# A transformer layer with pooled mixing, differential attention and a convolutional feed-forward

A Trainium2 kernel in Tile, and a series of changes to it. Each change is traced through the code, then its result is given.

The first loop takes blocks `b` from -1 to 15: `norm_block` normalises and transposes, `qkv_block` projects head 0, `u_block` and `u_transpose` fill `uT`, and `pool_block` generators, stepped by `advance`, turn each `uT` into the pooled half of `mix_d`. Four heads of attention follow; `drive` and `weave` interleave the code of `scores`, `values`, the next head's `project` and, beside the last head, `out_first`. The second half of the output projection and a feed-forward in two token halves end the kernel. Most matmul operands are split into a high and a low F32R part, and `mm3` adds three products in PSUM. SBUF pools stand on a left and a right stack, each tag has a fixed number of slots, and the framework derives all waits from the tiles that each instruction reads and writes.

## The inputs

The reference program's inputs, by name, type and shape:

~~~text
x: float32 [1, 2048, 1024]
meta_tokens: float32 [16, 1024]
norm_mix_g: float32 [1, 1024]
w_in: float32 [1, 1024, 2048]
w_pool: float32 [1, 4, 128, 128]
b_pool: float32 [1, 4, 128]
pool_scale: float32 [1, 512]
q_norm_g: float32 [1, 64]
k_norm_g: float32 [1, 64]
lambda_q1: float32 [1, 64]
lambda_k1: float32 [1, 64]
lambda_q2: float32 [1, 64]
lambda_k2: float32 [1, 64]
subln_g: float32 [1, 128]
w_out: float32 [1, 1024, 1024]
norm_ffn_g: float32 [1, 1024]
w_up: float32 [1, 1024, 5632]
conv_w: float32 [1, 3, 5632]
conv_b: float32 [1, 5632]
w_down: float32 [1, 2816, 1024]
~~~

## The kernel

This version passes the check below.

~~~python
from contextlib import ExitStack
import concourse.bass as bass
import concourse.tile as tile
from concourse import mybir
from concourse.masks import make_identity
from concourse._compat import with_exitstack
F32 = mybir.dt.float32
F32R = mybir.dt.float32r
BF16 = mybir.dt.bfloat16
AF = mybir.ActivationFunctionType
ALU = mybir.AluOpType
AX = mybir.AxisListType
PSUM = bass.MemoryType.PSUM
P = 128
D = 1024
KC = D // P
NX = 2048
NM = 16
L = NX + NM
NB = NX // P
H = 4
DH = 64
FF = 2816
NF = FF // P
EPS = 1e-6
WINDOWS = (2, 4, 8, 16)
LAM_INIT = 0.2
NEG = -1.0e30
P1_BUFS = 4
P2_BUFS = 2
AT_BUFS = 3
PV_LAG = 1
LEAD = 0.85
LEAD3 = 0.9
GROUPS = (0, 1, 2, 3)
@with_exitstack
def layer_kernel(
    ctx: ExitStack,
    tc: tile.TileContext,
    x, meta, norm_mix_g, w_in, w_pool, b_pool, pool_scale, q_norm_g, k_norm_g,
    lq1, lk1, lq2, lk2, subln_g, w_out, norm_ffn_g, w_up, conv_w, conv_b, w_down, out,
):
    nc = tc.nc
    nc.scalar.preload_act_table_set("natural_log_exp_and_others")
    x2 = x[0]
    out2 = out[0]
    nT_d = tc.dram_tile([2, KC, P, L], F32, name="nT_d")
    qk_d = [tc.dram_tile([2, 2, P, L], F32, name=f"qk_d{h}") for h in range(H)]
    v_d = [tc.dram_tile([L, 2, P], F32, name=f"v_d{h}") for h in range(H)]
    mix_d = tc.dram_tile([2, 2, 4, P, L], F32, name="mix_d")
    n2_d = tc.dram_tile([KC, P, L], F32, name="n2_d")
    h1_d = tc.dram_tile([L, D], F32, name="h1_d")
    h2_d = tc.dram_tile([NX, D], F32, name="h2_d")
    const = ctx.enter_context(tc.tile_pool(name="const", bufs=1))
    ident = const.tile([P, P], F32, name="ident")
    make_identity(nc, ident)
    ident_bf = const.tile([P, P], BF16, name="ident_bf")
    nc.vector.tensor_copy(ident_bf, ident)
    mask_f = const.tile([P, P], F32, name="mask_f")
    nc.gpsimd.memset(mask_f, 0.0)
    nc.gpsimd.affine_select(
        out=mask_f, in_=mask_f, pattern=[[-1, P]], compare_op=ALU.is_ge,
        fill=NEG, base=0, channel_multiplier=1,
    )
    mask_bf = const.tile([P, P], BF16, name="mask_bf")
    nc.vector.tensor_copy(mask_bf, mask_f)
    ones_m = const.tile([P, P], F32, name="ones_m")
    nc.vector.memset(ones_m, 1.0 / P)
    eps_t = const.tile([P, 1], F32, name="eps_t")
    nc.vector.memset(eps_t, EPS)
    qgain = const.tile([P, 1], F32, name="qgain")
    kgain = const.tile([P, 1], F32, name="kgain")
    for c in range(2):
        nc.sync.dma_start(qgain[c * DH:(c + 1) * DH, :], q_norm_g.rearrange("o d -> d o"))
        nc.sync.dma_start(kgain[c * DH:(c + 1) * DH, :], k_norm_g.rearrange("o d -> d o"))
    nc.vector.tensor_scalar(qgain, qgain, DH ** -0.5, None, ALU.mult)
    sub_g = const.tile([P, 1], F32, name="sub_g")
    nc.sync.dma_start(sub_g, subln_g.rearrange("o d -> d o"))
    nc.vector.tensor_scalar(sub_g, sub_g, 1.0 - LAM_INIT, None, ALU.mult)
    bp = const.tile([P, 4], F32, name="bp")
    nc.sync.dma_start(bp, b_pool[0].rearrange("g p -> p g"))
    psc = const.tile([P, 4], F32, name="psc")
    nc.sync.dma_start(psc, pool_scale[0].rearrange("(g p) -> p g", p=P))
    lamv = const.tile([P, 4, DH], F32, name="lamv")
    for i, t in enumerate((lq1, lk1, lq2, lk2)):
        nc.sync.dma_start(lamv[:, i, :], t[0].partition_broadcast(P))
    lamp = const.tile([P, 2, DH], F32, name="lamp")
    nc.vector.tensor_tensor(lamp, lamv[:, 0::2, :], lamv[:, 1::2, :], ALU.mult)
    lams = const.tile([P, 2], F32, name="lams")
    nc.vector.tensor_reduce(lams, lamp, AX.X, ALU.add)
    nc.scalar.activation(lams, lams, AF.Exp)
    lamrow = const.tile([P, 2], F32, name="lamrow")
    nc.vector.memset(lamrow[:, 0:1], 1.0)
    nc.vector.tensor_tensor(lamrow[:, 1:2], lams[:, 1:2], lams[:, 0:1], ALU.subtract)
    nc.vector.tensor_scalar(lamrow[:, 1:2], lamrow[:, 1:2], LAM_INIT, None, ALU.subtract)
    def rsqrt_small(pool, ms, shape, tag):
        rows = ms.shape[0]
        ln = pool.tile(shape, F32, name=f"{tag}_ln")[:rows]
        y = pool.tile(shape, F32, name=f"{tag}_y")[:rows]
        t = pool.tile(shape, F32, name=f"{tag}_t")[:rows]
        r = pool.tile(shape, F32, name=f"{tag}_r")[:rows]
        nc.scalar.activation(ln, ms, AF.Ln)
        nc.scalar.activation(y, ln, AF.Exp, scale=-0.5)
        nc.vector.scalar_tensor_tensor(t, y, -0.5, y, ALU.mult, ALU.mult)
        nc.vector.tensor_tensor(t, t, ms, ALU.mult)
        nc.vector.scalar_tensor_tensor(r, t, 1.5, y, ALU.add, ALU.mult)
        return r
    def rms_rows(pool, h, T, tag):
        ss = pool.tile([P, 1], F32, name=f"{tag}_ss")[:T]
        junk = pool.tile([P, D], BF16, name=f"{tag}_junk", bufs=1)[:T]
        nc.scalar.activation(junk, h, AF.Square, accum_out=ss)
        nc.vector.tensor_scalar(ss, ss, 1.0 / D, EPS, ALU.mult, ALU.add)
        return rsqrt_small(pool, ss, [P, 1], tag)
    def split(src, hi, lo):
        nc.scalar.copy(hi, src)
        nc.vector.tensor_tensor(lo, src, hi.bitcast(F32), ALU.subtract)
    def transpose_split(ps_pool, n, T, hi, lo):
        for half in range(2):
            pt = ps_pool.tile([P, 4, P], F32, name="pt")
            for j in range(4):
                kc = half * 4 + j
                nc.tensor.transpose(pt[:, j, :T], n[:T, kc * P:(kc + 1) * P], ident[:T, :T])
            split(pt[:, :, :T], hi[:, half * 4:half * 4 + 4, :T], lo[:, half * 4:half * 4 + 4, :T])
    def mm3(ps, pairs):
        n = len(pairs)
        for i, (a_hi, a_lo, b_hi, b_lo) in enumerate(pairs):
            nc.tensor.matmul(ps, a_hi, b_hi, start=(i == 0), stop=False)
            nc.tensor.matmul(ps, a_hi, b_lo, start=False, stop=False)
            nc.tensor.matmul(ps, a_lo, b_hi, start=False, stop=(i == n - 1))
    LEFT = dict(side="left", reuse_waits="tile")
    RIGHT = dict(side="right", reuse_waits="tile")
    kv = [tc.alloc_tile_pool(name="kv0", bufs=1, **RIGHT), None]
    wip = tc.alloc_tile_pool(name="wip", bufs=1, **RIGHT)
    inp = tc.alloc_tile_pool(name="inp", bufs=2, **RIGHT)
    nrm = tc.alloc_tile_pool(name="nrm", bufs=2, **RIGHT)
    sml = ctx.enter_context(tc.tile_pool(name="sml", bufs=3, **LEFT))
    def load_w(h):
        whi, wlo = [], []
        src = w_in[0, :, 512:2048].rearrange("k (a c) -> k a c", a=3)[:, :, h * P:(h + 1) * P]
        for kc in range(KC):
            raw = wip.tile([P, 3 * P], F32, name="wraw", bufs=2)
            hi = wip.tile([P, 3 * P], F32R, name=f"whi{kc}")
            lo = wip.tile([P, 3 * P], F32R, name=f"wlo{kc}")
            nc.sync.dma_start(raw.rearrange("p (a c) -> p a c", a=3), src[kc * P:(kc + 1) * P])
            split(raw, hi, lo)
            whi.append(hi)
            wlo.append(lo)
        return whi, wlo
    def block(b):
        return (NM, 0) if b < 0 else (P, NM + b * P)
    def norm_block(b, ptr, g_row):
        T, pos = block(b)
        h = nrm.tile([P, D], F32, name="h", bufs=3)
        nc.sync.dma_start(h[:T], meta if b < 0 else x2[b * P:(b + 1) * P, :])
        r = rms_rows(nrm, h[:T], T, "n1")
        n = nrm.tile([P, D], F32, name="n")
        nc.vector.scalar_tensor_tensor(n[:T], h[:T], r, g_row[:T], ALU.mult, ALU.mult)
        if b % 2:
            nT = inp.tile([P, 2, KC, P], F32R, name="nT")
        else:
            nT = nrm.tile([P, 2, KC, P], F32R, name="nTa")
        transpose_split(ptr, n, T, nT[:, 0], nT[:, 1])
        nc.sync.dma_start(
            nT_d[:, :, :, pos:pos + T].rearrange("a k p t -> p (a k) t"),
            nT[:, :, :, :T].rearrange("p a k t -> p (a k) t").bitcast(F32))
        return nT
    def qkv_block(h, b, nT, whi, wlo, ppm, ptr):
        T, pos = block(b)
        ps = ppm.tile([P, 512], F32, name="pm")
        mm3(ps[:T, :3 * P], [(nT[:, 0, kc, :T], nT[:, 1, kc, :T], whi[kc], wlo[kc]) for kc in range(KC)])
        sq = inp.tile([P, 2 * P], F32, name="sq", bufs=1)
        nc.scalar.activation(sq[:T], ps[:T, :2 * P], AF.Square)
        ss = sml.tile([P, 4], F32, name="ssq")[:T]
        nc.vector.tensor_reduce(ss, sq[:T].rearrange("p (a d) -> p a d", d=DH), AX.X, ALU.add)
        nc.vector.tensor_scalar(ss, ss, 1.0 / DH, EPS, ALU.mult, ALU.add)
        vt = inp.tile([P, 2, P], F32R, name="vt")
        split(ps[:T, 2 * P:3 * P], vt[:T, 0], vt[:T, 1])
        nc.sync.dma_start(v_d[h][pos:pos + T], vt[:T].bitcast(F32))
        r2 = rsqrt_small(sml, ss, [P, 4], "qk")
        qn = inp.tile([P, 2 * P], F32, name="qn")
        nc.vector.tensor_tensor(
            qn[:T].rearrange("p (a d) -> p a d", d=DH),
            ps[:T, :2 * P].rearrange("p (a d) -> p a d", d=DH),
            r2.unsqueeze(2).broadcast_to([T, 4, DH]),
            ALU.mult,
        )
        return qn
    def qk_store(h, b, qn, ptr):
        T, pos = block(b)
        pt = ptr.tile([P, 4, P], F32, name="pt")
        qT = inp.tile([P, 2, 2, P], F32R, name="qT")
        for g, gain in enumerate((qgain, kgain)):
            nc.tensor.transpose(pt[:, g, :T], qn[:T, g * P:(g + 1) * P], ident[:T, :T])
            nc.scalar.activation(qT[:, 0, g, :T], pt[:, g, :T], AF.Copy, scale=gain)
            nc.vector.scalar_tensor_tensor(
                qT[:, 1, g, :T], pt[:, g, :T], gain, qT[:, 0, g, :T].bitcast(F32),
                ALU.mult, ALU.subtract,
            )
        nc.sync.dma_start(
            qk_d[h][:, :, :, pos:pos + T].rearrange("a s p t -> p (a s) t"),
            qT[:, :, :, :T].rearrange("p a s t -> p (a s) t").bitcast(F32),
        )
    def alloc_kv(h):
        pool = kv[h % 2]
        ks = pool.tile([P, 2, L], F32R, name=f"ks{h % 2}")
        vs = pool.tile([P, NB, 2, P], F32R, name=f"vs{h % 2}")
        vm = pool.tile([NM, 2, P], F32R, name=f"vm{h % 2}")
        return ks, vs, vm
    def load_kv(h, part, tiles):
        ks, vs, vm = tiles
        t0, t1 = (0 if part == 0 else NM + part * 512), NM + (part + 1) * 512
        for a in range(2):
            nc.sync.dma_start(
                ks[a * DH:(a + 1) * DH, :, t0:t1].bitcast(F32),
                qk_d[h][a, 1, :, t0:t1].rearrange("(c d) t -> d c t", c=2),
            )
        if part == 0:
            nc.sync.dma_start(vm.bitcast(F32), v_d[h][0:NM])
        nc.sync.dma_start(
            vs[:, 4 * part:4 * part + 4].bitcast(F32),
            v_d[h][NM + part * 512:t1].rearrange("(b p) a e -> p b a e", p=P))
    class Mixer:
        def __init__(self, pool, groups, width, eng):
            self.pool, self.groups, self.width, self.G = pool, groups, NM + width, len(groups)
            self.eng = eng
            n, g0 = self.G, groups[0]
            self.whi, self.wlo = [], []
            for kc in range(KC):
                raw = pool.tile([P, n * P], F32, name="uraw")
                nc.sync.dma_start(raw, w_in[0, kc * P:(kc + 1) * P, g0 * P:(g0 + n) * P])
                hi = pool.tile([P, n * P], F32R, name=f"uhi{kc}", bufs=1)
                lo = pool.tile([P, n * P], F32R, name=f"ulo{kc}", bufs=1)
                split(raw, hi, lo)
                self.whi.append(hi)
                self.wlo.append(lo)
            praw = pool.tile([P, n, P], F32, name="praw", bufs=1)
            nc.sync.dma_start(praw, w_pool[0, g0:g0 + n].rearrange("g c d -> c g d"))
            self.phi = pool.tile([P, n, P], F32R, name="phi", bufs=1)
            self.plo = pool.tile([P, n, P], F32R, name="plo", bufs=1)
            split(praw, self.phi, self.plo)
            self.cnt = pool.tile([P, n, NM], F32, name="cnt", bufs=1)
            for t in range(NM):
                nc.gpsimd.memset(self.cnt[:, :, t:t + 1], 1.0 / (t + 1))
            for i, g in enumerate(groups):
                nc.gpsimd.memset(self.cnt[:, i, WINDOWS[g] - 1:], 1.0 / WINDOWS[g])
        def next_tile(self, prev, end):
            uT = self.pool.tile([P, self.G, self.width], F32, name="uT")
            if prev is None:
                nc.gpsimd.memset(uT[:, :, 0:NM], 0.0)
            else:
                nc.gpsimd.tensor_copy(uT[:, :, 0:NM], prev[:, :, end - NM:end])
            return uT
        def pool_block(self, first, i, uT, n, p0, ppm):
            g = self.groups[i]
            w = WINDOWS[g]
            end = NM + n
            s = uT[:, i]
            step = 1
            while step < w:
                s2 = self.pool.tile([P, self.width], F32, name="ps")
                self.eng.tensor_tensor(
                    s2[:, 2 * step - 1:end], s[:, 2 * step - 1:end], s[:, step - 1:end - step], ALU.add)
                s = s2
                step *= 2
            yield
            d = self.pool.tile([P, self.width], F32, name="pd")
            nc.vector.scalar_tensor_tensor(
                d[:, NM:end], s[:, NM:end], 1.0 / w, uT[:, i, NM:end], ALU.mult, ALU.subtract)
            if first:
                nc.vector.tensor_tensor(d[:, NM:2 * NM], s[:, NM:2 * NM], self.cnt[:, i], ALU.mult)
                nc.vector.tensor_tensor(d[:, NM:2 * NM], d[:, NM:2 * NM], uT[:, i, NM:2 * NM], ALU.subtract)
            dhl = self.pool.tile([P, 2, self.width], F32R, name="pdhl")
            nc.scalar.copy(dhl[:, 0, NM:end], d[:, NM:end])
            self.eng.tensor_tensor(dhl[:, 1, NM:end], d[:, NM:end], dhl[:, 0, NM:end].bitcast(F32), ALU.subtract)
            yield
            ps = ppm.tile([P, 512], F32, name="pm")[:, :n]
            mm3(ps, [(self.phi[:, i], self.plo[:, i], dhl[:, 0, NM:end], dhl[:, 1, NM:end])])
            y = self.pool.tile([P, self.width], F32, name="py")[:, :n]
            nc.vector.tensor_scalar(y, ps, bp[:, g:g + 1], psc[:, g:g + 1], ALU.add, ALU.mult)
            yh = self.pool.tile([P, 2, self.width], F32R, name="pyh")[:, :, :n]
            nc.scalar.copy(yh[:, 0], y)
            yield
            self.eng.tensor_tensor(yh[:, 1], y, yh[:, 0].bitcast(F32), ALU.subtract)
            nc.sync.dma_start(
                mix_d[0, :, g, :, p0:p0 + n].rearrange("a p t -> p a t"), yh.bitcast(F32))
    upl = tc.alloc_tile_pool(name="upl", bufs=2, **RIGHT)
    GT = 2 * P
    with tc.tile_pool(name="apm", bufs=4, space=PSUM, reuse_waits="tile") as ppm, \
            tc.tile_pool(name="aptr", bufs=4, space=PSUM, reuse_waits="tile") as ptr:
        g_row = nrm.tile([P, D], F32, name="g_row", bufs=1)
        nc.sync.dma_start(g_row, norm_mix_g[0].partition_broadcast(P))
        nTs = [norm_block(-1, ptr, g_row)]
        wcur = load_w(0)
        nTs.append(norm_block(0, ptr, g_row))
        mixer = Mixer(upl, GROUPS, NM + GT, nc.vector)
        NA = len(GROUPS)
        def u_block(b, nT):
            T, pos = block(b)
            ps = ppm.tile([P, 512], F32, name="pm")[:, :NA * P]
            mm3(ps[:T], [
                (nT[:, 0, kc, :T], nT[:, 1, kc, :T], mixer.whi[kc], mixer.wlo[kc]) for kc in range(KC)])
            un = upl.tile([P, NA * P], F32, name="un")
            nc.scalar.copy(un[:T], ps[:T])
            return un
        def u_transpose(b, un, uT):
            T, pos = block(b)
            pt = ptr.tile([P, 4, P], F32, name="pt")[:, :NA]
            for g in range(NA):
                nc.tensor.transpose(pt[:, g, :T], un[:T, g * P:(g + 1) * P], ident[:T, :T])
            off = NM if b < 0 else NM + (NM if b < 2 else 0) + (b % 2) * P
            nc.scalar.copy(uT[:, :, off:off + T], pt[:, :, :T])
        kv0 = alloc_kv(0)
        last = None
        uT = None
        todo = []
        def advance(n):
            for t in list(todo[:n]):
                if next(t, 0) == 0:
                    todo.remove(t)
        for b in range(-1, NB):
            nT = nTs.pop(0)
            qn = qkv_block(0, b, nT, *wcur, ppm, ptr)
            if b + 2 < NB:
                nTs.append(norm_block(b + 2, ptr, g_row))
            advance(4)
            un = u_block(b, nT)
            if last is not None:
                qk_store(0, *last, ptr)
            if b % 4 == 0 and b > 0:
                load_kv(0, b // 4 - 1, kv0)
            last = (b, qn)
            if b < 0 or (b % 2 == 0 and b > 0):
                uT = mixer.next_tile(uT, NM + GT + (NM if b == 2 else 0))
            advance(4)
            u_transpose(b, un, uT)
            if b >= 0 and b % 2 == 1:
                first = b == 1
                p0 = 0 if first else NM + (b - 1) * P
                for i in range(NA):
                    todo.append(mixer.pool_block(first, i, uT, GT + (NM if first else 0), p0, ppm))
        qk_store(0, *last, ptr)
        load_kv(0, 3, kv0)
        while todo:
            advance(4)
        wcur = load_w(1)
    upl.release()
    nrm.release()
    kv[1] = tc.alloc_tile_pool(name="kv1", bufs=1, **LEFT)
    ap = tc.alloc_tile_pool(name="ap", bufs=2, **LEFT)
    ptr = tc.alloc_tile_pool(name="aptr2", bufs=2, space=PSUM, reuse_waits="tile")
    ppm = tc.alloc_tile_pool(name="apm2", bufs=2, space=PSUM, reuse_waits="tile")
    pps = tc.alloc_tile_pool(name="aps", bufs=3, space=PSUM, reuse_waits="tile")
    ppo = tc.alloc_tile_pool(name="apo", bufs=1, space=PSUM, reuse_waits="tile")
    QP = 2 * P
    def subln(o_ps, N, stores):
        o = ap.tile([P, QP], F32, name="o")[:, :N]
        nc.scalar.copy(o, o_ps)
        sq = ap.tile([P, QP], F32, name="osq", bufs=1)[:, :N]
        nc.scalar.activation(sq, o, AF.Square)
        ms = ptr.tile([P, 512], F32, name="pt")[:, :N]
        nc.tensor.matmul(ms, ones_m, sq, start=True, stop=True)
        y = ap.tile([P, QP], F32, name="oy", bufs=1)[:, :N]
        t = ap.tile([P, QP], F32, name="osq", bufs=1)[:, :N]
        nc.scalar.activation(y, ms, AF.Ln, bias=eps_t)
        nc.scalar.activation(y, y, AF.Exp, scale=-0.5)
        nc.gpsimd.tensor_tensor(t, y, y, ALU.mult)
        nc.vector.scalar_tensor_tensor(t, ms, EPS, t, ALU.add, ALU.mult)
        nc.gpsimd.tensor_scalar(t, t, -0.5, 1.5, ALU.mult, ALU.add)
        nc.gpsimd.tensor_tensor(y, y, t, ALU.mult)
        nc.vector.scalar_tensor_tensor(o, o, sub_g, y, ALU.mult, ALU.mult)
        oh = ap.tile([P, 2, QP], F32R, name="oh")
        nc.scalar.copy(oh[:, 0, :N], o)
        nc.gpsimd.tensor_tensor(oh[:, 1, :N], o, oh[:, 0, :N].bitcast(F32), ALU.subtract)
        for dst, sl in stores:
            nc.sync.dma_start(dst, oh[:, :, sl].bitcast(F32))
    def load_q(h, n):
        qs = ap.tile([P, 2, 2, QP], F32R, name="qs")
        p0 = NM + n * QP
        for r in range(2):
            for a in range(2):
                nc.sync.dma_start(
                    qs[r * DH:(r + 1) * DH, :, a, :].bitcast(F32),
                    qk_d[h][a, 0, :, p0:p0 + QP].rearrange("(c d) t -> d c t", c=2),
                )
        return qs
    def scores(qs, n, ks, res):
        for ib in range(2):
            i = n * 2 + ib
            U = 1 + 8 * (i + 1)
            npc = -(-U // 32)
            cuts = [16 * (U * a // npc) for a in range(npc + 1)]
            nm = sml.tile([P, 2, 5], F32, name="nm")[:, :, :npc]
            ls = sml.tile([P, 2, 5], F32, name="ls")[:, :, :npc]
            pt = [ap.tile([P, L], F32, name="p1", bufs=P1_BUFS), ap.tile([P, L], F32, name="p2", bufs=P2_BUFS)]
            for c in range(2):
                for ch in range(npc):
                    k0, k1 = cuts[ch:ch + 2]
                    s_ps = pps.tile([P, 512], F32, name="s_ps")
                    src = s_ps[:, :k1 - k0]
                    diag = ch == npc - 1
                    for a in range(2):
                        nc.tensor.matmul(
                            src, qs[:, c, a, ib * P:(ib + 1) * P], ks[:, c, k0:k1],
                            start=(a == 0), stop=(a == 1 and not diag))
                    if diag:
                        nc.tensor.matmul(
                            s_ps[:, k1 - k0 - P:k1 - k0], ident_bf, mask_bf, start=False, stop=True)
                    nc.vector.tensor_reduce(nm[:, c, ch:ch + 1], src, AX.X, ALU.max, negate=True)
                    nc.scalar.activation(
                        pt[c][:, k0:k1], src, AF.Exp, bias=nm[:, c, ch:ch + 1],
                        accum_out=ls[:, c, ch:ch + 1])
                    yield 0.85e-3 * (k1 - k0)
            rr = sml.tile([P, 2], F32, name="rr")
            if npc == 1:
                nc.vector.reciprocal(rr, ls[:, :, 0])
                nc.vector.tensor_tensor(rr, rr, lamrow, ALU.mult)
                fac = rr.unsqueeze(2)
            else:
                mn = sml.tile([P, 2], F32, name="mn")
                nc.vector.tensor_reduce(mn, nm, AX.X, ALU.min)
                fac = sml.tile([P, 2, 5], F32, name="fac")[:, :, :npc]
                nc.vector.tensor_tensor(
                    fac, mn.unsqueeze(2).broadcast_to([P, 2, npc]), nm, ALU.subtract)
                nc.scalar.activation(fac, fac, AF.Exp)
                nc.vector.tensor_tensor(ls, fac, ls, ALU.mult)
                nc.vector.tensor_reduce(rr, ls, AX.X, ALU.add)
                nc.vector.reciprocal(rr, rr)
                nc.vector.tensor_tensor(rr, rr, lamrow, ALU.mult)
                nc.vector.tensor_tensor(fac, fac, rr.unsqueeze(2).broadcast_to([P, 2, npc]), ALU.mult)
            for ch in range(npc):
                k0, k1 = cuts[ch:ch + 2]
                a1 = pt[0][:, k0:k1]
                nc.scalar.activation(a1, a1, AF.Copy, scale=fac[:, 0, ch:ch + 1])
                nc.vector.scalar_tensor_tensor(
                    a1, pt[1][:, k0:k1], fac[:, 1, ch:ch + 1], a1, ALU.mult, ALU.add)
            res.append(pt[0])
    def values(h, n, a, vs, vm):
        o_ps = ppo.tile([P, 512], F32, name="o_ps")[:, :QP]
        def pv(vhi, vlo, at, q0, first, last):
            dst = o_ps[:, q0:]
            nc.tensor.matmul(dst, vhi, at[0], start=first, stop=False)
            nc.tensor.matmul(dst, vhi, at[1], start=False, stop=False)
            nc.tensor.matmul(dst, vlo, at[0], start=False, stop=last)
        pt = ptr.tile([P, 512], F32, name="pt")
        for ib in range(2):
            nc.tensor.transpose(pt[:NM, ib * P:(ib + 1) * P], a[ib][:, 0:NM], ident)
        atm = ap.tile([P, 2, 512], F32R, name="at", bufs=AT_BUFS)[:NM, :, :QP]
        split(pt[:NM, :QP], atm[:, 0], atm[:, 1])
        pv(vm[:, 0], vm[:, 1], (atm[:, 0], atm[:, 1]), 0, True, False)
        late = []
        def products(m, at):
            for jj in range(2):
                j = 2 * m + jj
                q0 = 0 if m < n or jj == 0 else P
                sl = slice(jj * QP, (jj + 1) * QP - q0)
                pv(vs[:, j, 0], vs[:, j, 1], (at[:, 0, sl], at[:, 1, sl]), q0, False,
                   m == n and jj == 1)
        for m in range(n + 1):
            pt = ptr.tile([P, 512], F32, name="pt")
            width = 512 if m < n else 3 * P
            for jj in range(2):
                j = 2 * m + jj
                for ib in range(2):
                    if j > 2 * n + ib:
                        continue
                    off = jj * QP + (ib if m < n or jj == 0 else 0) * P
                    nc.tensor.transpose(
                        pt[:, off:off + P], a[ib][:, NM + j * P:NM + (j + 1) * P], ident)
            at = ap.tile([P, 2, 512], F32R, name="at", bufs=AT_BUFS)
            split(pt[:, :width], at[:, 0, :width], at[:, 1, :width])
            late.append((m, at))
            if len(late) > PV_LAG:
                products(*late.pop(0))
            yield 1.1
        for m, at in late:
            products(m, at)
        p0 = NM + n * QP
        subln(o_ps, QP, [
            (mix_d[1, :, h, :, p0:p0 + QP].rearrange("a p t -> p a t"), slice(0, QP))])
    NP = NB // 2
    SC = [0.85e-3 * sum(2 * (NM + P * (2 * n + ib + 1)) for ib in range(2)) for n in range(NP)]
    VL = [1.1 * (n + 1) for n in range(NP)]
    HEAD = sum(SC) + sum(VL)
    def weave(first, first_total, second, second_total):
        done_a = done_b = 0.0
        a_live = b_live = True
        while a_live or b_live:
            if a_live and (not b_live or done_a <= done_b):
                w = next(first, None)
                a_live = w is not None
                done_a += (w or 0) / first_total
            else:
                w = next(second, None)
                b_live = w is not None
                done_b += (w or 0) / second_total
            if w is not None:
                yield w
    carry = []
    def attend(h, ks, vs, vm):
        qs = load_q(h, 0)
        for n in range(NP):
            nxt = load_q(h, n + 1) if n + 1 < NP else None
            a = []
            sc = scores(qs, n, ks, a)
            if carry:
                va, tot = carry.pop()
                yield from weave(sc, SC[n], va, tot)
            else:
                yield from sc
            carry.append((values(h, n, a, vs, vm), VL[n]))
            qs = nxt
            if n == 0:
                yield None
    def project(h, out):
        whi, wlo = wcur
        tiles = alloc_kv(h)
        last = None
        for b in range(-1, NB):
            T, pos = block(b)
            nT = inp.tile([P, 2, KC, P], F32R, name="nT")
            nc.sync.dma_start(
                nT[:, :, :, :T].rearrange("p a k t -> p (a k) t").bitcast(F32),
                nT_d[:, :, :, pos:pos + T].rearrange("a k p t -> p (a k) t"))
            qn = qkv_block(h, b, nT, whi, wlo, ppm, ptr)
            if last is not None:
                qk_store(h, *last, ptr)
            if b % 4 == 0 and b > 0:
                load_kv(h, b // 4 - 1, tiles)
            last = (b, qn)
            yield 1
        qk_store(h, *last, ptr)
        load_kv(h, 3, tiles)
        out.append(tiles)
        if h + 1 < H:
            out.append(load_w(h + 1))
    def meta_queries(op):
        km = op.tile([P, H, 2, NM], F32R, name="km", bufs=1)
        qm = op.tile([P, H, 2, 2, NM], F32R, name="qm", bufs=1)
        vm_all = op.tile([NM, 2, H, P], F32R, name="vm_all", bufs=1)
        for h in range(H):
            nc.sync.dma_start(vm_all[:, :, h, :].bitcast(F32), v_d[h][0:NM])
            for r in range(2):
                rows = slice(r * DH, (r + 1) * DH)
                nc.sync.dma_start(
                    km[rows, h].bitcast(F32), qk_d[h][r, 1, :, 0:NM].rearrange("(c d) t -> d c t", c=2))
                for a in range(2):
                    nc.sync.dma_start(
                        qm[rows, h, :, a, :].bitcast(F32),
                        qk_d[h][a, 0, :, 0:NM].rearrange("(c d) t -> d c t", c=2))
        sm_ps = pps.tile([P, 512], F32, name="s_ps")
        for h in range(H):
            for c in range(2):
                dst = sm_ps[:NM, (2 * h + c) * NM:(2 * h + c + 1) * NM]
                nc.tensor.matmul(dst, qm[:, h, c, 0], km[:, h, c], start=True, stop=False)
                nc.tensor.matmul(dst, qm[:, h, c, 1], km[:, h, c], start=False, stop=True)
        s8v = op.tile([NM, 8, NM], F32, name="s8v", bufs=1)
        nc.vector.tensor_tensor(
            s8v, sm_ps[:NM, 0:128].rearrange("p (a t) -> p a t", t=NM),
            mask_f[:NM, 0:NM].unsqueeze(1).broadcast_to([NM, 8, NM]), ALU.add)
        sm_m = op.tile([NM, 8], F32, name="sm_m", bufs=1)
        nc.vector.tensor_reduce(sm_m, s8v, AX.X, ALU.max)
        nc.vector.tensor_tensor(s8v, s8v, sm_m.unsqueeze(2).broadcast_to([NM, 8, NM]), ALU.subtract)
        nc.scalar.activation(s8v, s8v, AF.Exp)
        nc.vector.tensor_reduce(sm_m, s8v, AX.X, ALU.add)
        nc.vector.reciprocal(sm_m, sm_m)
        nc.vector.tensor_tensor(
            sm_m.rearrange("p (h c) -> p h c", c=2), sm_m.rearrange("p (h c) -> p h c", c=2),
            lamrow[:NM].unsqueeze(1).broadcast_to([NM, H, 2]), ALU.mult)
        nc.vector.tensor_tensor(s8v, s8v, sm_m.unsqueeze(2).broadcast_to([NM, 8, NM]), ALU.mult)
        am = op.tile([NM, H, NM], F32, name="am", bufs=1)
        s8p = s8v.rearrange("p (h c) t -> p h c t", c=2)
        nc.vector.tensor_tensor(am, s8p[:, :, 0], s8p[:, :, 1], ALU.add)
        pt = ptr.tile([P, 512], F32, name="pt")
        for h in range(H):
            nc.tensor.transpose(pt[:NM, h * NM:(h + 1) * NM], am[:, h], ident[:NM, :NM])
        amh = op.tile([NM, 2, H, NM], F32R, name="amh", bufs=1)
        split(pt[:NM, 0:H * NM].rearrange("p (h t) -> p h t", t=NM), amh[:, 0], amh[:, 1])
        om_ps = ptr.tile([P, 512], F32, name="pt")
        for h in range(H):
            mm3(om_ps[:, h * NM:(h + 1) * NM], [
                (vm_all[:, 0, h], vm_all[:, 1, h], amh[:, 0, h], amh[:, 1, h])
            ])
        subln(om_ps[:, :H * NM], H * NM, [
            (mix_d[1, :, h, :, 0:NM].rearrange("a p t -> p a t"), slice(h * NM, (h + 1) * NM))
            for h in range(H)
        ])
    def drive(main, main_total, side, side_total, lead):
        done_m = done_s = 0.0
        live = side is not None
        for w in main:
            done_m += (w or 0) / main_total
            while live and done_s * lead <= done_m:
                w = next(side, None)
                live = w is not None
                done_s += (w or 0) / side_total
        while live:
            live = next(side, None) is not None
    cur = kv0
    for h in range(H):
        if h < H - 1:
            nxt = []
            drive(attend(h, *cur), HEAD, project(h + 1, nxt), NB + 1, LEAD)
            cur = nxt[0]
            wcur = nxt[-1]
        else:
            main = attend(h, *cur)
            while next(main) is not None:
                pass
            inp.release()
            wip.release()
            kv[0].release()
            mqp = tc.alloc_tile_pool(name="mqp", bufs=1, **RIGHT)
            meta_queries(mqp)
            mqp.release()
            owp = tc.alloc_tile_pool(name="owp", bufs=1, **RIGHT)
            osp = tc.alloc_tile_pool(name="osp", bufs=2, **RIGHT)
            ohi = [owp.tile([P, D], F32R, name=f"ohi{kc}") for kc in range(KC)]
            olo = [owp.tile([P, D], F32R, name=f"olo{kc}") for kc in range(KC)]
            def out_weights(kc):
                for hf in range(2):
                    cs = slice(hf * 512, (hf + 1) * 512)
                    raw = osp.tile([P, 512], F32, name="oraw")
                    nc.sync.dma_start(raw, w_out[0, kc * P:(kc + 1) * P, cs])
                    split(raw, ohi[kc][:, cs], olo[kc][:, cs])
            def out_half(b, k0, base):
                T, pos = block(b)
                mt = osp.tile([P, 2, 4, P], F32R, name="mt")
                nc.sync.dma_start(
                    mt[:, :, :, :T].rearrange("p a k t -> p (a k) t").bitcast(F32),
                    mix_d[k0 // 4, :, :, :, pos:pos + T].rearrange("a k p t -> p (a k) t"))
                xt = osp.tile([P, D], F32, name="xt", bufs=3)
                nc.sync.dma_start(xt[:T], base)
                for hf in range(2):
                    cs = slice(hf * 512, (hf + 1) * 512)
                    ps = ppm.tile([P, 512], F32, name="pm")[:T]
                    mm3(ps, [
                        (mt[:, 0, k, :T], mt[:, 1, k, :T], ohi[k0 + k][:, cs], olo[k0 + k][:, cs])
                        for k in range(4)])
                    nc.vector.tensor_tensor(xt[:T, cs], ps, xt[:T, cs], ALU.add)
                return xt
            def out_first():
                for kc in range(4):
                    out_weights(kc)
                for b in range(-1, NB):
                    T, pos = block(b)
                    xt = out_half(b, 0, meta if b < 0 else x2[b * P:(b + 1) * P, :])
                    nc.sync.dma_start(h1_d[pos:pos + T, :], xt[:T])
                    if b >= NB - 8 and b % 2 == 0:
                        out_weights(4 + (b - NB + 8) // 2)
                    yield 1
            drive(main, HEAD, out_first(), NB + 1, LEAD3)
    for va, _ in carry:
        for _ in va:
            pass
    ppo.release()
    pps.release()
    ap.release()
    kv[1].release()
    NBK = 3
    TB = 342
    NIN = NBK * TB + 2
    TOK = 1024
    GD = 2
    fnp = tc.alloc_tile_pool(name="fnp", bufs=1, **LEFT)
    uwp = tc.alloc_tile_pool(name="uwp", bufs=2, **LEFT)
    def load_up(ch):
        raw = uwp.tile([P, KC, P], F32, name="uraw")
        nc.sync.dma_start(
            raw, w_up[0, :, ch * P:(ch + 1) * P].rearrange("(k p) f -> p k f", p=P))
        wh = uwp.tile([P, KC, P], F32R, name="uwh")
        wl = uwp.tile([P, KC, P], F32R, name="uwl")
        split(raw, wh, wl)
        return wh, wl
    fnT = [fnp.tile([P, 2, 4, NIN], F32R, name=f"fnT{q}") for q in range(2)]
    with tc.tile_pool(name="os", bufs=2, **LEFT) as sp:
        g_row = sp.tile([P, D], F32, name="g2_row", bufs=1)
        nc.sync.dma_start(g_row, norm_ffn_g[0].partition_broadcast(P))
        def out_block(b):
            T, pos = block(b)
            xt = out_half(b, 4, h1_d[pos:pos + T, :])
            if b >= 0:
                nc.sync.dma_start(h2_d[b * P:(b + 1) * P, :], xt)
            r = rms_rows(sml, xt[:T], T, "n2")
            nc.vector.scalar_tensor_tensor(xt[:T], xt[:T], r, g_row[:T], ALU.mult, ALU.mult)
            return xt
        def out_finish(b, n):
            T, pos = block(b)
            if b >= 7:
                n2T = sp.tile([P, KC, P], F32, name="n2T")
            for q in range(2):
                pt = ptr.tile([P, 512], F32, name="pt").rearrange("p (j t) -> p j t", t=P)
                for j in range(4):
                    kc = q * 4 + j
                    nc.tensor.transpose(pt[:, j, :T], n[:T, kc * P:(kc + 1) * P], ident[:T, :T])
                if b < 8:
                    t0 = max(0, pos - (NM - 4))
                    src = pt[:, :, T - 4:T] if b < 0 else pt
                    cols = slice(t0, t0 + (4 if b < 0 else T))
                    split(src, fnT[q][:, 0, :, cols], fnT[q][:, 1, :, cols])
                if b >= 7:
                    nc.scalar.copy(n2T[:, q * 4:q * 4 + 4], pt)
            if b >= 7:
                nc.sync.dma_start(n2_d[:, :, pos:pos + T].rearrange("k p t -> p k t"), n2T)
        last = None
        for b in range(-1, NB):
            n = out_block(b)
            if last is not None:
                out_finish(*last)
            last = (b, n)
        out_finish(*last)
        up0 = [load_up(0), load_up(NF)]
    ppm.release()
    ptr.release()
    osp.release()
    owp.release()
    with tc.tile_pool(name="fc", bufs=1, **RIGHT) as cp, \
            tc.tile_pool(name="fw", bufs=2, **RIGHT) as wp, \
            tc.tile_pool(name="fs", bufs=1, **RIGHT) as sp, \
            tc.tile_pool(name="fg", bufs=3, **RIGHT) as gp, \
            tc.tile_pool(name="fpu", bufs=2, space=PSUM, reuse_waits="tile") as ppu, \
            tc.tile_pool(name="fpd", bufs=2, space=PSUM, reuse_waits="tile") as ppd:
        craw = cp.tile([2 * NF, 4, P], F32, name="craw")
        for t in range(3):
            nc.sync.dma_start(craw[:, t, :], conv_w[0, t].rearrange("(c p) -> c p", p=P))
        nc.sync.dma_start(craw[:, 3, :], conv_b[0].rearrange("(c p) -> c p", p=P))
        cw = cp.tile([P, 4, 2 * NF], F32, name="cw")
        pt = ppd.tile([P, 512], F32, name="pd")
        for t in range(4):
            nc.tensor.transpose(pt[:, t * P:t * P + 2 * NF], craw[:, t, :], ident[:2 * NF, :2 * NF])
        nc.vector.tensor_copy(cw, pt.rearrange("p (t c) -> p t c", t=4)[:, :, :2 * NF])
        for half in range(2):
            if half == 1:
                fnT = [fnp.tile([P, 2, 4, NIN], F32R, name=f"fnT{q}") for q in range(2)]
                c0 = NM - 4 + TOK
                for kc in range(KC):
                    for c in range(0, NIN, NIN // 2):
                        cs = slice(c, c + NIN // 2)
                        raw = cp.tile([P, NIN // 2], F32, name="nraw", bufs=2)
                        nc.sync.dma_start(raw, n2_d[kc, :, c0 + c:c0 + c + NIN // 2])
                        split(raw, fnT[kc // 4][:, 0, kc % 4, cs], fnT[kc // 4][:, 1, kc % 4, cs])
            acc = [cp.tile([P, D], F32, name=f"acc{b}") for b in range(8)]
            for b in range(8):
                nc.sync.dma_start(acc[b], h2_d[half * TOK + b * P:half * TOK + (b + 1) * P, :])
            def up(j):
                cc = []
                for part in range(2):
                    ch = part * NF + j
                    wh, wl = up0.pop(0) if up0 else load_up(ch)
                    ps = ppu.tile([P, NBK, 512], F32, name="pu")
                    for kc in range(KC):
                        for wt, a in ((wh, 0), (wh, 1), (wl, 0)):
                            for bk in range(NBK):
                                nc.tensor.matmul(
                                    ps[:, bk, :TB + 2], wt[:, kc], fnT[kc // 4][:, a, kc % 4, bk * TB:bk * TB + TB + 2],
                                    start=(kc == 0 and a == 0 and wt is wh),
                                    stop=(kc == KC - 1 and wt is wl))
                    c = sp.tile([P, NBK, TB], F32, name=f"c{part}", bufs=2)
                    nc.scalar.activation(
                        c, ps[:, :, 2:TB + 2], AF.Identity, bias=cw[:, 3, ch:ch + 1], scale=cw[:, 2, ch:ch + 1])
                    for t in (1, 0):
                        nc.vector.scalar_tensor_tensor(
                            c, ps[:, :, t:TB + t], cw[:, t, ch:ch + 1], c, ALU.mult, ALU.add)
                    cc.append(c)
                nc.scalar.activation(cc[0], cc[0], AF.Silu)
                nc.vector.tensor_tensor(cc[0], cc[0], cc[1], ALU.mult)
                g = gp.tile([P, 2, NBK, TB], F32R, name="g")
                split(cc[0], g[:, 0], g[:, 1])
                raw = wp.tile([P, D], F32, name="draw")
                nc.sync.dma_start(raw, w_down[0, j * P:(j + 1) * P, :])
                dh = wp.tile([P, D], F32R, name="dwh", bufs=3)
                dl = wp.tile([P, D], F32R, name="dwl", bufs=3)
                split(raw, dh, dl)
                return g.rearrange("p a b t -> p a (b t)"), dh, dl
            def down(grp, end=False):
                for b in range(8):
                    tk = slice(2 + b * P, 2 + (b + 1) * P)
                    for hf in range(2):
                        cs = slice(hf * 512, (hf + 1) * 512)
                        ps = ppd.tile([P, 512], F32, name="pd")
                        mm3(ps, [(g[:, 0, tk], g[:, 1, tk], dh[:, cs], dl[:, cs]) for g, dh, dl in grp])
                        nc.vector.tensor_tensor(acc[b][:, cs], ps, acc[b][:, cs], ALU.add)
                        if end:
                            r0 = half * TOK + b * P
                            nc.sync.dma_start(out2[r0:r0 + P, cs], acc[b][:, cs])
            grp = []
            for j in range(NF):
                grp.append(up(j))
                if len(grp) == 2 and j < 2:
                    down(grp[:1])
                    grp = grp[1:]
                if len(grp) == GD + 1:
                    down(grp[:GD])
                    grp = grp[GD:]
            down(grp, True)
    uwp.release()
    fnp.release()
_INS = ['x', 'meta_tokens', 'norm_mix_g', 'w_in', 'w_pool', 'b_pool', 'pool_scale', 'q_norm_g', 'k_norm_g',
        'lambda_q1', 'lambda_k1', 'lambda_q2', 'lambda_k2', 'subln_g', 'w_out', 'norm_ffn_g',
        'w_up', 'conv_w', 'conv_b', 'w_down']
_OUTS = [((1, 2048, 1024), 'float32')]
def kernel(**inputs):
    import numpy as _np
    import concourse.bacc as _bacc
    import concourse.tile as _tile
    from concourse import mybir as _mybir
    from concourse.bass_utils import run_bass_kernel_spmd as _run
    nc = _bacc.Bacc("TRN2", target_bir_lowering=False, num_devices=1)
    arrays, args = {}, []
    for name in _INS:
        a = _np.ascontiguousarray(inputs[name])
        arrays[f"in_{name}_dram"] = a
        args.append(nc.dram_tensor(f"in_{name}_dram", a.shape, _mybir.dt.from_np(a.dtype), kind="ExternalInput").ap())
    for i, (shape, dtype) in enumerate(_OUTS):
        dt = _mybir.dt.from_np(_np.dtype(dtype))
        args.append(nc.dram_tensor(f"out_{i}_dram", shape, dt, kind="ExternalOutput").ap())
    with _tile.TileContext(nc) as tc:
        layer_kernel(tc, *args)
    r = _run(nc, [arrays], core_ids=[0])
    return r.results[0]["out_0_dram"]
~~~

## The check

Each version is built for the chip and then run in the instruction-level simulator with its race detector on. The run must end, and the outputs must be finite and agree with the reference within bounds. A version can fail by a data race (a PSUM bank conflict among them), a semaphore race, a deadlock, NaN or inf, wrong values, a read of memory that it has not written, or a refusal by the build. The simulator fills memory that was never written with NaN and refuses most reads of bytes that still belong to an earlier tile. Tile gives a tile its slot at its first write; tiles of one tag take their slots in the order in which the code first writes them, while other ready work may be reordered; a deadlock over slots is found when the kernel is built.

## Change 1, to the kernel above

~~~diff
--- before.py
+++ after.py
@@ -314,7 +314,7 @@
         uT = None
         todo = []
         def advance(n):
-            for t in list(todo[:n]):
+            for t in todo[:n]:
                 if next(t, 0) == 0:
                     todo.remove(t)
         for b in range(-1, NB):
@@ -322,7 +322,6 @@
             qn = qkv_block(0, b, nT, *wcur, ppm, ptr)
             if b + 2 < NB:
                 nTs.append(norm_block(b + 2, ptr, g_row))
-            advance(4)
             un = u_block(b, nT)
             if last is not None:
                 qk_store(0, *last, ptr)
@@ -331,7 +330,7 @@
             last = (b, qn)
             if b < 0 or (b % 2 == 0 and b > 0):
                 uT = mixer.next_tile(uT, NM + GT + (NM if b == 2 else 0))
-            advance(4)
+            advance(2)
             u_transpose(b, un, uT)
             if b >= 0 and b % 2 == 1:
                 first = b == 1
@@ -341,7 +340,7 @@
         qk_store(0, *last, ptr)
         load_kv(0, 3, kv0)
         while todo:
-            advance(4)
+            advance(2)
         wcur = load_w(1)
     upl.release()
     nrm.release()
~~~

The change drops the `advance(4)` after `norm_block`, cuts the other calls of `advance`, in the block loop and in the tail, from four generators to two, and iterates the slice `todo[:n]` directly. Two things are to be checked: whether each `uT` can be read out by its `pool_block` generators before its slot is needed again, and whether the `pm` slots taken in code order form no circular wait with `un` and `pt`.

`pool_block` has three `yield`s, so a generator needs four steps, and one `advance(2)` per block gives a pair four blocks. Four generators join `todo` at each odd block from `b=1`. Those of `b=1` fill blocks 2 to 9 and the first pair of `b=3` fills 10 to 13. The second pair reaches `dhl` at `b=15` and `pm` in the tail; those of `b=5` come later still. The `uT` of `b=8` needs the slot of `b=4`, which the generators of `b=5` read, since the slot of `b=6` holds its own `prev`.

Their third `pd` needs a slot from their first two, which wait for `pdhl`. Both `pdhl` slots belong to the second pair of `b=3` until its `mm3`. Its `pm` tiles follow the `pm` of `qkv_block` for block 14, which needs `norm_block` for block 14, called at `b=12`, and so a `pt`. All four `pt` are held by `u_transpose` of blocks 8 to 11, which copy into the `uT` of `b=8` and its successor. The circle is closed: a deadlock.

Verdict: it deadlocks.

Result: the version deadlocked.

~~~text
DeadlockException: Deadlock detected!
Tile wraw_3001 (needed by I-3004, InstDMACopy from kernel.py::144) is waiting for a slot of tag 'wraw' (without tag= or offset=, a tile's tag is its name) of pool 'wip' (bufs=2); all of that tag's slots are held by wraw_2989, wraw_2995.
Tile whi0_2990 (needed by I-2993, InstTensorCopy from kernel.py::115) is waiting for a slot of tag 'whi0' (without tag= or offset=, a tile's tag is its name) of pool 'wip' (bufs=1); all of that tag's slots are held by whi0_180.
Tile whi1_2996 (needed by I-2999, InstTensorCopy from kernel.py::115) is waiting for a slot of tag 'whi1' (without tag= or offset=, a tile's tag is its name) of pool 'wip' (bufs=1); all of that tag's slots are held by whi1_186.
[cut]
~~~

## Change 2, to the kernel above

~~~diff
--- before.py
+++ after.py
@@ -314,9 +314,10 @@
         uT = None
         todo = []
         def advance(n):
-            for t in list(todo[:n]):
-                if next(t, 0) == 0:
-                    todo.remove(t)
+            for t in todo[:n]:
+                for _ in t:
+                    pass
+            del todo[:n]
         for b in range(-1, NB):
             nT = nTs.pop(0)
             qn = qkv_block(0, b, nT, *wcur, ppm, ptr)
@@ -577,8 +578,10 @@
         split(pt[:NM, 0:H * NM].rearrange("p (h t) -> p h t", t=NM), amh[:, 0], amh[:, 1])
         om_ps = ptr.tile([P, 512], F32, name="pt")
         for h in range(H):
+            vm = op.tile([NM, 2, P], F32R, name="vm", bufs=2)
+            nc.sync.dma_start(vm.bitcast(F32), v_d[h][0:NM])
             mm3(om_ps[:, h * NM:(h + 1) * NM], [
-                (vm_all[:, 0, h], vm_all[:, 1, h], amh[:, 0, h], amh[:, 1, h])
+                (vm[:, 0], vm[:, 1], amh[:, 0, h], amh[:, 1, h])
             ])
         subln(om_ps[:, :H * NM], H * NM, [
             (mix_d[1, :, h, :, 0:NM].rearrange("a p t -> p a t"), slice(h * NM, (h + 1) * NM))
~~~

The change makes `advance` run each chosen `pool_block` generator to its end, and makes `meta_queries` load a two-buffered `vm` per head for the `mm3` products while `vm_all` is still loaded. Two things are to be checked: whether `pool_block`, run in one go, finds its `ps`, `pd` and `pm` slots free in order, and whether each `vm` keeps its head's rows until `mm3` has read them.

Four generators join `todo` at each odd block. In the next even block the `advance(4)` after `norm_block` runs all four to their end and `del todo[:n]` empties the list, ahead of that block's `next_tile`; the tail does so for the set of `b=15`. Inside one generator each `ps` add reads only the tile before it, and `d` reads the last, so with two slots a third `ps` finds the first one's readers earlier in the code. `pd`, `pdhl`, `py` and `pyh` are taken once per generator, and all their readers stand in that generator. `pm` is read by the `tensor_scalar` into `y`, right after `mm3`. Plain code order therefore grants every slot.

`vm` has two slots for four heads. Head 2's load first writes a slot that head 0's three matmuls must release, so the rows of `v_d[0]` stay until `mm3` has read them; head 3 waits for head 1 likewise. `vm_all` is written and left unread, which costs 4 KiB. `mqp` then needs under 9 KiB, where `kv[0]` alone has just returned 33 KiB. Both places hold.

Verdict: it passes the check.

Result: the version passed the check.

## Change 3, to the kernel above

~~~diff
--- before.py
+++ after.py
@@ -733,11 +733,9 @@
                 fnT = [fnp.tile([P, 2, 4, NIN], F32R, name=f"fnT{q}") for q in range(2)]
                 c0 = NM - 4 + TOK
                 for kc in range(KC):
-                    for c in range(0, NIN, NIN // 2):
-                        cs = slice(c, c + NIN // 2)
-                        raw = cp.tile([P, NIN // 2], F32, name="nraw", bufs=2)
-                        nc.sync.dma_start(raw, n2_d[kc, :, c0 + c:c0 + c + NIN // 2])
-                        split(raw, fnT[kc // 4][:, 0, kc % 4, cs], fnT[kc // 4][:, 1, kc % 4, cs])
+                    raw = cp.tile([P, NIN], F32, name="nraw", bufs=2)
+                    nc.sync.dma_start(raw, n2_d[kc, :, c0:c0 + NIN])
+                    split(raw, fnT[kc // 4][:, 0, kc % 4], fnT[kc // 4][:, 1, kc % 4])
             acc = [cp.tile([P, D], F32, name=f"acc{b}") for b in range(8)]
             for b in range(8):
                 nc.sync.dma_start(acc[b], h2_d[half * TOK + b * P:half * TOK + (b + 1) * P, :])
~~~

The change loads each row of `n2_d` for the second half in one transfer into an `nraw` tile of `NIN` columns and splits it whole, instead of in two halves. Two things are to be checked: whether the `fc` pool with two full-width `nraw` buffers fits in SBUF beside `fnp`, `uwp`, `fw`, `fs` and `fg`, and whether the single slice covers exactly the `n2_d` columns that `fnT` needs.

`fnp` holds two `fnT` of 2·4·1028·4 bytes, 64.25 KiB together. `uwp` holds six 4 KiB tiles, 24 KiB; `fw` holds two `draw`, three `dwh` and three `dwl`, 32 KiB; `fs` holds two each of `c0` and `c1`, 16.1 KiB. `const` and `sml` are still open with about 7.4 KiB. In `fc`, `acc` takes 32 KiB, `craw` and `cw` 2.7, and two `nraw` of 1028 floats about 8, where 514 floats took about 4. The sum is about 186.5 KiB.

The Trainium skill's page "SBUF — State Buffer" gives about 208 KiB usable per partition, which leaves about 21.4. `fg` asks for three `g` of 2·3·342·4 bytes, about 24.1 KiB, and cannot be placed.

The columns are right: `c0` is 16 − 4 + 1024 = 1036, and `c0 + NIN` is 2064, which is `L`. `out_finish` writes `n2_d` from column 912 on, so the single slice reads only written data. The size alone makes the build refuse the pool `fg`.

Verdict: the build refuses it.

Result: the version was refused by the build.

~~~text
ValueError: Not enough space for pool "fg" with 24.09375 kb per partition, max_allocated=0 in MemoryType.SB. There was 21.28125 kb per partition left
  Pool allocated at kernel.py:719
  line 815, in kernel: layer_kernel(tc, *args)
~~~

## Change 4, to the kernel above

~~~diff
--- before.py
+++ after.py
@@ -639,8 +639,6 @@
                     nc.vector.tensor_tensor(xt[:T, cs], ps, xt[:T, cs], ALU.add)
                 return xt
             def out_first():
-                for kc in range(4):
-                    out_weights(kc)
                 for b in range(-1, NB):
                     T, pos = block(b)
                     xt = out_half(b, 0, meta if b < 0 else x2[b * P:(b + 1) * P, :])
@@ -713,6 +711,7 @@
     ptr.release()
     osp.release()
     owp.release()
+    kv[0].release()
     with tc.tile_pool(name="fc", bufs=1, **RIGHT) as cp, \
             tc.tile_pool(name="fw", bufs=2, **RIGHT) as wp, \
             tc.tile_pool(name="fs", bufs=1, **RIGHT) as sp, \
~~~

The change removes the loop in `out_first` that calls `out_weights` for the first four chunks, and adds a `kv[0].release()` after `owp.release()`. Two things are to be checked: whether `ohi[0]` to `ohi[3]` and their `olo` partners are written before `out_half` reads them, and whether `kv[0]` is released exactly once and in stack order.

`out_weights(kc)` is the only writer of `ohi[kc]` and `olo[kc]`. The call that remains, `out_weights(4 + (b - NB + 8) // 2)`, runs at `b=8`, 10, 12 and 14 and covers chunks 4 to 7. `out_half(b, 0, ...)` reads `ohi[0]` to `ohi[3]` and their `olo` partners from `b=-1` on. Those eight tiles now have no writer, so `mm3` would multiply by memory that was never written. That is a fault by itself.

`kv[0]` is allocated once, as `kv0`; only `kv[1]` is assigned again later. In the `else` branch, entered once at `h=3`, the lines `inp.release()`, `wip.release()` and `kv[0].release()` already give it back before `mqp` is allocated. The new `kv[0].release()` after `owp.release()` therefore releases the same pool a second time.

This line is Python that executes while `layer_kernel` is traced, whereas the missing writes matter only to the instructions that are scheduled and run afterwards. The second release is met first, and the build refuses the version there.

Verdict: the build refuses it.

Result: the version was refused by the build.

~~~text
AssertionError: Pool already released
  line 816, in kernel: layer_kernel(tc, *args)
  line 714, in layer_kernel: kv[0].release()
~~~

## Change 5, on top of change 2

~~~diff
--- before.py
+++ after.py
@@ -28,9 +28,10 @@
 NEG = -1.0e30
 P1_BUFS = 4
 P2_BUFS = 2
-AT_BUFS = 3
+AT_BUFS = 2
 PV_LAG = 1
 LEAD = 0.85
+LEAD2 = 0.85
 LEAD3 = 0.9
 GROUPS = (0, 1, 2, 3)
 @with_exitstack
@@ -323,7 +324,6 @@
             qn = qkv_block(0, b, nT, *wcur, ppm, ptr)
             if b + 2 < NB:
                 nTs.append(norm_block(b + 2, ptr, g_row))
-            advance(4)
             un = u_block(b, nT)
             if last is not None:
                 qk_store(0, *last, ptr)
@@ -332,7 +332,7 @@
             last = (b, qn)
             if b < 0 or (b % 2 == 0 and b > 0):
                 uT = mixer.next_tile(uT, NM + GT + (NM if b == 2 else 0))
-            advance(4)
+            advance(2)
             u_transpose(b, un, uT)
             if b >= 0 and b % 2 == 1:
                 first = b == 1
@@ -537,9 +537,7 @@
     def meta_queries(op):
         km = op.tile([P, H, 2, NM], F32R, name="km", bufs=1)
         qm = op.tile([P, H, 2, 2, NM], F32R, name="qm", bufs=1)
-        vm_all = op.tile([NM, 2, H, P], F32R, name="vm_all", bufs=1)
         for h in range(H):
-            nc.sync.dma_start(vm_all[:, :, h, :].bitcast(F32), v_d[h][0:NM])
             for r in range(2):
                 rows = slice(r * DH, (r + 1) * DH)
                 nc.sync.dma_start(
@@ -598,33 +596,47 @@
                 done_s += (w or 0) / side_total
         while live:
             live = next(side, None) is not None
+    def out_weights(kc):
+        for hf in range(2):
+            cs = slice(hf * 512, (hf + 1) * 512)
+            raw = owp.tile([P, 512], F32, name="oraw", bufs=2)
+            nc.sync.dma_start(raw, w_out[0, kc * P:(kc + 1) * P, cs])
+            split(raw, ohi[kc][:, cs], olo[kc][:, cs])
+    def last_project(out):
+        nonlocal owp
+        yield from project(H - 1, out)
+        inp.release()
+        wip.release()
+        owp = tc.alloc_tile_pool(name="owp", bufs=1, **RIGHT)
+        ohi.extend(owp.tile([P, D], F32R, name=f"ohi{kc}") for kc in range(4))
+        olo.extend(owp.tile([P, D], F32R, name=f"olo{kc}") for kc in range(4))
+        for kc in range(4):
+            out_weights(kc)
+            yield 0.25
+    owp = None
+    ohi, olo = [], []
     cur = kv0
     for h in range(H):
         if h < H - 1:
             nxt = []
-            drive(attend(h, *cur), HEAD, project(h + 1, nxt), NB + 1, LEAD)
+            if h < H - 2:
+                drive(attend(h, *cur), HEAD, project(h + 1, nxt), NB + 1, LEAD)
+                wcur = nxt[-1]
+            else:
+                drive(attend(h, *cur), HEAD, last_project(nxt), NB + 2, LEAD2)
             cur = nxt[0]
-            wcur = nxt[-1]
         else:
             main = attend(h, *cur)
             while next(main) is not None:
                 pass
-            inp.release()
-            wip.release()
-            kv[0].release()
+            osp = tc.alloc_tile_pool(name="osp", bufs=2, **RIGHT)
             mqp = tc.alloc_tile_pool(name="mqp", bufs=1, **RIGHT)
             meta_queries(mqp)
             mqp.release()
-            owp = tc.alloc_tile_pool(name="owp", bufs=1, **RIGHT)
-            osp = tc.alloc_tile_pool(name="osp", bufs=2, **RIGHT)
-            ohi = [owp.tile([P, D], F32R, name=f"ohi{kc}") for kc in range(KC)]
-            olo = [owp.tile([P, D], F32R, name=f"olo{kc}") for kc in range(KC)]
-            def out_weights(kc):
-                for hf in range(2):
-                    cs = slice(hf * 512, (hf + 1) * 512)
-                    raw = osp.tile([P, 512], F32, name="oraw")
-                    nc.sync.dma_start(raw, w_out[0, kc * P:(kc + 1) * P, cs])
-                    split(raw, ohi[kc][:, cs], olo[kc][:, cs])
+            tail = alloc_kv(0)
+            for t, lst in ((tail[0].rearrange("p c t -> p (c t)"), ohi),
+                           (tail[1].rearrange("p b a e -> p (b a e)"), olo)):
+                lst.extend(t[:, i * D:(i + 1) * D] for i in range(4))
             def out_half(b, k0, base):
                 T, pos = block(b)
                 mt = osp.tile([P, 2, 4, P], F32R, name="mt")
@@ -642,8 +654,6 @@
                     nc.vector.tensor_tensor(xt[:T, cs], ps, xt[:T, cs], ALU.add)
                 return xt
             def out_first():
-                for kc in range(4):
-                    out_weights(kc)
                 for b in range(-1, NB):
                     T, pos = block(b)
                     xt = out_half(b, 0, meta if b < 0 else x2[b * P:(b + 1) * P, :])
@@ -716,6 +726,7 @@
     ptr.release()
     osp.release()
     owp.release()
+    kv[0].release()
     with tc.tile_pool(name="fc", bufs=1, **RIGHT) as cp, \
             tc.tile_pool(name="fw", bufs=2, **RIGHT) as wp, \
             tc.tile_pool(name="fs", bufs=1, **RIGHT) as sp, \
~~~

The change thins the `advance` calls, sets `AT_BUFS` to 2, drops `vm_all`, loads the first output weights in `last_project`, and keeps the other four chunks in new `ks0` and `vs0` tiles of `kv[0]`. Two things are to be checked: whether those tiles are written only after head 2's attention has finished reading their slots, and whether `owp`, `osp` and `mqp` fit in SBUF above `kv[0]`.

`alloc_kv(0)` requests `ks0` and `vs0` from single-slot tags, so their first write waits for head 2's readers. At `h=3`, `while next(main) is not None` runs `attend` through n=0, where `weave` exhausts the `values` left in `carry`; all of head 2's reads thus precede `out_weights(4)` at `b=8`. Four slices of 1024 columns fit the 4128 of `ks0` and the 4096 of `vs0`. `kv[0].release()` runs once, after `owp`, the pool above it.

On the left stand `const` and `sml` with 7.4 KiB, `kv[1]` with 33.1, and `ap` with 72.4. On the right stand `kv[0]` with 33.1, `owp` with 36, `osp` with 20 and `mqp` with 4.8, since `last_project` released `inp` and `wip`. The sum is about 206.8 KiB, under the 208 on the Trainium skill's page "SBUF — State Buffer".

With `PV_LAG` 1 at most two `at` are live. `advance(2)` drains two generators per block, so the four queued at one odd block end by the next, ahead of the `next_tile` that takes their `uT` slot; the tail drains those of `b=15`. Everything holds.

Verdict: it passes the check.

Result: the version passed the check.

## Change 6, on top of change 5

~~~diff
--- before.py
+++ after.py
@@ -537,7 +537,9 @@
     def meta_queries(op):
         km = op.tile([P, H, 2, NM], F32R, name="km", bufs=1)
         qm = op.tile([P, H, 2, 2, NM], F32R, name="qm", bufs=1)
+        vm_all = op.tile([NM, 2, H, P], F32R, name="vm_all", bufs=1)
         for h in range(H):
+            nc.sync.dma_start(vm_all[:, :, h, :].bitcast(F32), v_d[h][0:NM])
             for r in range(2):
                 rows = slice(r * DH, (r + 1) * DH)
                 nc.sync.dma_start(
~~~

The change restores the `vm_all` tile in `meta_queries` and its load for each head, while `mm3` continues to read the per-head `vm`. Two things are to be checked: whether `mqp` with `vm_all` fits in SBUF while `kv[0]`, `owp`, `osp`, `kv[1]` and `ap` are allocated, and whether a `vm_all` that is written and never read is released properly with `mqp`.

When `mqp` is allocated, the left side holds `const` and `sml` with 7.4 KiB, `kv[1]` with 33.1 and `ap` with 72.4, of which the two `at` are 8. The right side holds `kv[0]` with 33.1, `owp` with 36 (eight 4 KiB weight tiles and two `oraw` of 2 KiB) and `osp` with 20 (two `mt` and three `xt` of 4 KiB). Together that is about 202.1 KiB. With about 208 KiB usable per partition, just under 6 remain.

`mqp` needs `km` 512 bytes, `qm` 1024, `s8v` 512, `am` 256, `amh` 512, `sm_m` 32 and two `vm` of 1024, which is 4896 bytes. `vm_all` adds 2·4·128·4 = 4096 bytes on each partition, although only `NM` partitions are used. The total of 8992 bytes, about 8.8 KiB, exceeds what is left.

The release is in order: an unread tile has only its loads to wait for, and `mqp.release()` follows `meta_queries(mqp)` with `mqp` on top of `osp`. The space decides, and the build refuses `mqp`.

Verdict: the build refuses it.

Result: the version was refused by the build.

~~~text
ValueError: Not enough space for pool "mqp" with 8.78125 kb per partition, max_allocated=0 in MemoryType.SB. There was 5.78125 kb per partition left
  Pool allocated at kernel.py:635
  line 833, in kernel: layer_kernel(tc, *args)
~~~

## Change 7, to the kernel above

~~~diff
--- before.py
+++ after.py
@@ -314,7 +314,7 @@
         uT = None
         todo = []
         def advance(n):
-            for t in list(todo[:n]):
+            for t in todo[:n]:
                 if next(t, 0) == 0:
                     todo.remove(t)
         for b in range(-1, NB):
@@ -322,7 +322,6 @@
             qn = qkv_block(0, b, nT, *wcur, ppm, ptr)
             if b + 2 < NB:
                 nTs.append(norm_block(b + 2, ptr, g_row))
-            advance(4)
             un = u_block(b, nT)
             if last is not None:
                 qk_store(0, *last, ptr)
@@ -341,7 +340,7 @@
         qk_store(0, *last, ptr)
         load_kv(0, 3, kv0)
         while todo:
-            advance(4)
+            advance(2)
         wcur = load_w(1)
     upl.release()
     nrm.release()
~~~

The change removes the `advance(4)` after `norm_block`, keeps the one before `u_transpose`, uses `advance(2)` in the closing loop, and iterates the slice `todo[:n]` directly. Two things are to be checked: whether the `pool_block` readers of each `uT` can finish before a later `uT` needs its slot, and whether the code order of `pm` tiles leaves no circular wait through `un`, `pt` and `uT`.

A slice is already a copy, so `for t in todo[:n]` is safe while `todo.remove(t)` runs. One `advance(4)` per block takes a set of four through its four steps: the set of `b=1` in blocks 2 to 5, `b=3` in 6 to 9, `b=5` in 10 to 13, `b=7` in 14, 15 and the tail. A set frees its `uT` with its `d` reads; its later `pd` wait for its first `dhl`, whose `pdhl` slots need the preceding set's `mm3`. So the `uT` of `b=8` waits for `mm3` in block 8, that of `b=10` for block 12, those of `b=12` and `b=14` for the tail.

Before block 12's `pm`, only `u_transpose` of 10 and 11 keep `pt`, two of four; the transposes alone free `un`. Before the tail, blocks 12 to 15 may keep `pt`, but the last `norm_block`, at `b=13`, comes with one held, and the fourth is taken after `u_block` of 15. The tail's `advance(2)` then finishes pairs in queue order, with `pm` free. No circle forms.

Verdict: it passes the check.

Result: the version passed the check.

## Change 8, on top of change 5

~~~diff
--- before.py
+++ after.py
@@ -28,7 +28,7 @@
 NEG = -1.0e30
 P1_BUFS = 4
 P2_BUFS = 2
-AT_BUFS = 2
+AT_BUFS = 3
 PV_LAG = 1
 LEAD = 0.85
 LEAD2 = 0.85
~~~

The change raises `AT_BUFS` from 2 to 3, giving the `at` tag in pool `ap` a third buffer. Two things are to be checked: whether `ap` with three `at` buffers fits in SBUF beside `kv[1]`, `kv[0]`, `owp`, `osp` and `mqp`, and whether `values` reads each `at` in `products` before its slot is written again.

An `at` tile is [P, 2, 512] in four bytes, 4 KiB per partition. `ap` then holds three `at` for 12 KiB, four `p1` and two `p2` of 8256 bytes for 48.4, two `qs` for 8, and `o`, `osq`, `oy` and `oh` for 8: 76.4 KiB. `const` and `sml` add 7.4, `kv[1]` 33.1, `kv[0]` 33.1, `owp` 36 and `osp` 20. That is about 206.1 KiB.

The Trainium skill's page "SBUF — State Buffer" gives about 208 KiB usable per partition, so less than 2 remain. `mqp` is allocated last, on top of `osp`, while `ap` is still open for head 3. It needs `km`, `qm`, `s8v`, `sm_m`, `am`, `amh` and two `vm`, 4896 bytes or about 4.8 KiB, and does not fit.

The second place holds. `late` keeps one entry beyond the current one, so `products` reads an `at` one turn after its `split`, and at most two are live; a third slot only loosens the order. The build refuses the pool `mqp`.

Verdict: the build refuses it.

Result: the version was refused by the build.

~~~text
ValueError: Not enough space for pool "mqp" with 4.78125 kb per partition, max_allocated=0 in MemoryType.SB. There was 1.78125 kb per partition left
  Pool allocated at kernel.py:633
  line 831, in kernel: layer_kernel(tc, *args)
~~~

## Change 9, to the kernel above

~~~diff
--- before.py
+++ after.py
@@ -322,7 +322,6 @@
             qn = qkv_block(0, b, nT, *wcur, ppm, ptr)
             if b + 2 < NB:
                 nTs.append(norm_block(b + 2, ptr, g_row))
-            advance(4)
             un = u_block(b, nT)
             if last is not None:
                 qk_store(0, *last, ptr)
~~~

The change removes the `advance(4)` between `norm_block` and `u_block`, so the queued `pool_block` generators are stepped once per block instead of twice. Two things are to be checked: whether each of the two `uT` slots can be freed by its `pool_block` readers when `next_tile` needs it, and whether `pm` tiles taken in code order by `pool_block` and `u_block` can all be granted without a circular wait.

`pool_block` takes four steps, and one `advance(4)` per block carries a set of four through them in four blocks: the set of `b=1` in 2 to 5, `b=3` in 6 to 9, `b=5` in 10 to 13, `b=7` in 14, 15 and the tail. A `uT` slot is free once its set's `d` lines have read it and `next_tile` has copied its tail. The third and fourth `pd` need the first two back, hence two `pdhl`, which the preceding set's `mm3` releases. So the `uT` of `b=8` needs `mm3` of block 8, that of `b=10` needs block 12, those of `b=12` and `b=14` need the tail.

The `pm` of block 12's generators follow `u_block` of 12. Until then only `u_transpose` of 10 and 11 keep `pt`, two of four, and their transposes already freed `un`. The tail's `pm` follow `u_block` of 15. The last `norm_block` runs at `b=13` with one `pt` kept, `qk_store` of 13 and 14 find one free, and the fourth goes to `u_transpose` of 15. Every `pm` can be granted in order.

Verdict: it passes the check.

Result: the version passed the check.

## Change 10, on top of change 5

~~~diff
--- before.py
+++ after.py
@@ -315,10 +315,9 @@
         uT = None
         todo = []
         def advance(n):
-            for t in todo[:n]:
-                for _ in t:
-                    pass
-            del todo[:n]
+            for t in list(todo[:n]):
+                if next(t, 0) == 0:
+                    todo.remove(t)
         for b in range(-1, NB):
             nT = nTs.pop(0)
             qn = qkv_block(0, b, nT, *wcur, ppm, ptr)
~~~

The change makes `advance` step each chosen `pool_block` generator once and remove it when exhausted, instead of running it to its end, with the block loop still calling `advance(2)` once. Two things are to be checked: whether the outstanding `pool_block` readers of a `uT` can finish before its slot is needed again, and whether the code order of `pm` tiles leaves no circular wait with `un` and `pt`.

Each `next(t, 0)` now does one of a generator's four steps, and `advance(2)` is called once per block, so a pair occupies four blocks while four generators arrive every two. The set queued at `b=1` takes blocks 2 to 9, the first pair of `b=3` takes 10 to 13, and the second pair writes `dhl` at `b=15` and reaches `pm` in the tail's first `advance(4)`. The set of `b=5` follows. It reads the `uT` of `b=4`, whose slot the `uT` of `b=8` needs; the other slot is the `prev` it copies from.

That set's third `pd` waits for its first two, these for `pdhl`, and both `pdhl` slots wait for the `mm3` of `b=3`'s second pair. Code order puts that `pm` behind `qkv_block` of block 14, whose `nT` comes from the `norm_block` at `b=12`. It needs a `pt`, but `u_transpose` of 8, 9, 10 and 11 hold all four, waiting to copy into the `uT` of `b=8` and its successor. Nothing on this circle can move: a deadlock.

Verdict: it deadlocks.

Result: the version deadlocked.

~~~text
DeadlockException: Deadlock detected!
Tile wraw_3001 (needed by I-3004, InstDMACopy from kernel.py::145) is waiting for a slot of tag 'wraw' (without tag= or offset=, a tile's tag is its name) of pool 'wip' (bufs=2); all of that tag's slots are held by wraw_2989, wraw_2995.
Tile whi0_2990 (needed by I-2993, InstTensorCopy from kernel.py::116) is waiting for a slot of tag 'whi0' (without tag= or offset=, a tile's tag is its name) of pool 'wip' (bufs=1); all of that tag's slots are held by whi0_180.
Tile whi1_2996 (needed by I-2999, InstTensorCopy from kernel.py::116) is waiting for a slot of tag 'whi1' (without tag= or offset=, a tile's tag is its name) of pool 'wip' (bufs=1); all of that tag's slots are held by whi1_186.
[cut]
~~~
